# A change to a kernel

A Trainium2 kernel in raw Bass. Each change is traced through the code before it is run; then its result is given, and at the end why.

## The inputs

From the reference program:

~~~python
D_MODEL = 1024
BATCH = 1
SEQ = 512
DEPTH = 2
GRID_W = 64
CTX_LEN = 256
ATTN_HEADS = 4
ATTN_HEAD_DIM = 64
ATTN_V_DIM = 2 * ATTN_HEAD_DIM
ATTN_WIDTH = ATTN_HEADS * ATTN_V_DIM
QK_WIDTH = ATTN_HEADS * 2 * ATTN_HEAD_DIM
POOL_WINDOWS = (2, 4, 8, 16)
POOL_WIDTH = D_MODEL // 4
POOL_GROUP = POOL_WIDTH // len(POOL_WINDOWS)
CONV_WIDTH = D_MODEL // 4
CONV_KERNEL = 31
CONV_PAD = CONV_KERNEL // 2
MIX_WIDTH = ATTN_WIDTH + POOL_WIDTH + CONV_WIDTH
IN_WIDTH = 2 * QK_WIDTH + ATTN_WIDTH + POOL_WIDTH + 2 * CONV_WIDTH
SPLITS = (QK_WIDTH, 2 * QK_WIDTH, 2 * QK_WIDTH + ATTN_WIDTH,
          2 * QK_WIDTH + ATTN_WIDTH + POOL_WIDTH,
          2 * QK_WIDTH + ATTN_WIDTH + POOL_WIDTH + CONV_WIDTH)
FFN_HIDDEN = ((8 * D_MODEL + 3 * 256 - 1) // (3 * 256)) * 256
ROPE_THETA = 10000.0
EPS = 1e-6
BLOCK_Q = 128
DEPTH_2 = 1
V_HEAD_DIM = 128
QK_NOPE_DIM = 128
QK_ROPE_DIM = 64
Q_LORA_RANK = 256
KV_LORA_RANK = 256
MLA_HEADS = D_MODEL // (2 * V_HEAD_DIM)
def setup_inputs(seed=0):
    out = dict(first_inputs(seed))
    for name, value in second_inputs(seed + 1).items():
        if name != "x":
            out[name + "_2"] = value
    return out
def setup_inputs(seed=0):
    import zlib
    import numpy as np
    out = dict(_drawn_inputs(seed))
    spreads = {}
    factors = {'b_mod': 3.061,
     'norm1_g': 8.0,
     'q_norm_g': 8.0,
     'k_norm_g': 8.0,
     'lambda_q1': 6.71,
     'lambda_k1': 8.0,
     'lambda_q2': 27.064,
     'lambda_k2': 2.846,
     'subln_g': 46.277,
     'pool_scale': 8.0,
     'conv_dw_b': 64.0,
     'conv_ln_g': 64.0,
     'conv_ln_b': 64.0,
     'norm2_g': 6.446,
     'ctx_2': 6.376,
     'c_ctx_2': 2.701,
     'b_mod_2': 2.929,
     'g_norm_mix_2': 4.187,
     'g_norm_ffn_2': 16.298,
     'g_q_norm_2': 24.841,
     'w_uq_2': 3.503,
     'g_kv_norm_2': 24.499,
     'lb_fwd_2': 8.0,
     'lb_bwd_2': 8.0,
     'g_hgrn_norm_2': 44.445}
    for name, (base, spread) in spreads.items():
        noise = np.random.default_rng([zlib.crc32(name.encode()), seed]).standard_normal(out[name].shape)
        drawn = base * np.exp(spread * noise) if base else spread * noise
        out[name] = __import__('jax').numpy.asarray(drawn.astype(out[name].dtype))
    for name, factor in factors.items():
        out[name] = (out[name] * factor).astype(out[name].dtype)
    return out
~~~

## The kernel

This version passes the check below. Parts that the changes do not touch are left out, as marked.

~~~python
import math
from contextlib import ExitStack
import numpy as np
import concourse.bass as bass
from concourse import mybir
F32 = mybir.dt.float32
F32R = mybir.dt.float32r
I32 = mybir.dt.int32
ALU = mybir.AluOpType
ACT = mybir.ActivationFunctionType
AXX = mybir.AxisListType.X
P = 128
D = 1024
KD = D // P
LAT, CTX = 512, 256
TOK = LAT + CTX
GRID_W = 64
EPS = 1e-6
THETA = 10000.0
HEADS = 4
DH = 64
# ... lines 22 to 32 left out
CHUNK = 64
NCH = TOK // CHUNK
NCH_LAT = LAT // CHUNK
# ... lines 36 to 40 left out
C_ID, C_ONE, C_BLK, C_SWA, C_SWB, C_MF, C_MB, C_INVI, C_INVE, C_EPS, C_N = (
    0, 128, 256, 384, 512, 640, 768, 896, 898, 930, 932)
def constants():
# ... lines 44 to 50 left out
    same = i[:, None] // CHUNK == i[None] // CHUNK
    c[:, C_MF:C_MF + P] = same & (i[:, None] <= i[None])
    c[:, C_MB:C_MB + P] = same & (i[:, None] >= i[None])
    for t in range(2):
        for half in range(2):
            w = WINDOWS[2 * t + half]
            rows = slice(64 * half, 64 * half + 64)
            c[rows, C_INVI + t] = np.float32(1.0 / w)
            left = [min(w, j + w - w // 2) for j in range(WPAD)]
            right = [min(w, WPAD - j + w // 2) for j in range(WPAD)]
            c[rows, C_INVE + 16 * t:C_INVE + 16 * t + 16] = (w / np.array(left + right)).astype(np.float32)
# ... lines 62 to 64 left out
    row, col = (tok // GRID_W).astype(np.float32), (tok % GRID_W).astype(np.float32)
    freq = (THETA ** (-np.arange(0, 32, 2, dtype=np.float32) / 32)).astype(np.float32)
    ang = np.concatenate([row[:, None] * freq, col[:, None] * freq], 1).astype(np.float32).T
# ... lines 68 to 87 left out
def program(nc, a, out, layers=3):
# ... lines 89 to 100 left out
    for l in range(3):
        us = []
        for h in range(HEADS):
            if l == 2:
                us += [dict(h=h, q=q * P, i=q, last=q == 3, k0=0, nk=TOK, g0=0, gw=LAT) for q in range(4)]
                continue
            us += [dict(h=h, q=q * P, i=q % 2, last=q % 2 == 1, k0=0, nk=TOK, g0=q // 2 * 2 * P, gw=2 * P)
                   for q in range(4)]
            if l == 0:
                us += [dict(h=h, q=LAT + q * P, i=q, last=q == 1, k0=LAT, nk=CTX, g0=LAT, gw=CTX) for q in range(2)]
# ... lines 111 to 158 left out
    with ctx:
# ... lines 160 to 163 left out
        const = sb("const", [P, C_N])
# ... lines 165 to 254 left out
        g_masked = mod_flat[:, HEADS * TOK:HEADS * TOK + 1024].rearrange("p (d s) -> p d s", d=2)
# ... lines 256 to 275 left out
        g_q2 = [spare_x(0), spare_x(2)]
        g_k = [halves(g_later(2 * TOK, LAT)), spare_x(3)]
# ... lines 278 to 282 left out
        def at_token(buffer, t, width):
            return buffer[:, t // half, t % half:t % half + width]
        ffn_sg = xg
        ffn_h = sq
        ps = ctx.enter_context(nc.psum_tensor("ps", [P, 4096], F32))
        ident = const[:, C_ID:C_ID + P]
        ones = const[:, C_ONE:C_ONE + P]
        eps = const[:, C_EPS:C_EPS + 1]
# ... lines 291 to 328 left out
        g_turned, g_a, g_kn, g_ds, g_am, g_s, g_o, g_saved = (sem("g_turned"), sem("g_a"), sem("g_kn"), sem("g_ds"),
                                                              sem("g_am"), sem("g_s"), sem("g_o"), sem("g_saved"))
# ... lines 331 to 355 left out
        def pair_out(copy, m, at):
# ... lines 357 to 359 left out
            else:
                ins = copy(modc[:, l % 2, 4 * p:4 * p + 4, 0:1], ps[:, at:at + 4].unsqueeze(2))
# ... lines 362 to 367 left out
        def pair_save(copy, n):
            if turned_pair(n):
                (l, p), first = pair_in_block[n], turn_columns(n, 0, 0) % 1024
# ... lines 371 to 373 left out
                frm = frm[:, :, first:first + 2 * chains * P].rearrange("p r (e c q) -> p r e c q", e=2, c=chains)
# ... lines 375 to 397 left out
        def _(sp):
            sp.dma_start(const[:, :], a["const"]).then_inc(const_in, 16)
# ... lines 400 to 407 left out
            def load_pair(m):
# ... lines 409 to 414 left out
                for ring in range(2):
                    cols = slice(512 * p + 256 * ring, 512 * p + 256 * ring + 256)
                    sp.dma_start(mod_w[:, ring, :].rearrange("p (k n) -> p k n", n=256),
                                 w_mod[l][:, cols].rearrange("(k p) n -> p k n", p=P)).then_inc(mod_landed, 16)
                cols = slice(512 * p, 512 * p + 512)
                sp.dma_start(mod_bias[0:1, :, :], b_mod[l][cols].rearrange("(o s n) -> o s n", o=1, s=2)
# ... lines 421 to 430 left out
            if layers > 2:
                late = load_after[base_ffn[0] + 36]
                assert late == [(2, 0)]
                del load_after[base_ffn[0] + 36]
                load_after[base_out[1] + 3] = late
# ... lines 436 to 446 left out
            def load_in(l, b):
# ... lines 448 to 455 left out
                for first, width in pieces:
                    src = w_in[l][:, first:first + width].rearrange("(k p) n -> p k n", p=P)
# ... lines 458 to 463 left out
            def load_cols(n, s, weights, cols, k):
                sp.wait_ge(lo_ready, n - 1)
                to = raw[:, s, 0:k * 256].rearrange("p (k n) -> p k n", n=256)
                src = weights[:, cols].rearrange("(k p) n -> p k n", p=P)
# ... lines 468 to 479 left out
            for l in range(layers):
# ... lines 481 to 499 left out
                for b in range(4):
                    load_cols(base_out[l] + b, b % 2, w_out[l], slice(256 * b, 256 * b + 256), KD)
# ... lines 502 to 517 left out
                for b_up, b_down, g0, g in ffn_blocks(l):
                    for i in range(g):
# ... lines 520 to 523 left out
                        cols = slice((g0 + i) * P, (g0 + i) * P + P)
                        for half, weights in ((0, w_gate[l]), (128, w_up[l])):
                            sp.dma_start(to[:, :, half:half + 128],
                                         weights[:, cols].rearrange("(k p) n -> p k n", p=P)
                                         ).then_inc(w_landed[s], 16)
                        load_pairs_after(n)
                    for b in range(4):
                        load_cols(b_down + b, b % 2, w_down[l][g0 * P:(g0 + g) * P, :], slice(256 * b, 256 * b + 256), g)
# ... lines 532 to 547 left out
        def token_columns(pe, at, square, tiles, first, last):
            for j in range(tiles):
                ins = pe.matmul(ps[:, at + j:at + j + 1], square[:, P * j:P * j + P], ones[:, 0:1],
                                start=first and j == 0, stop=last, skip_group_check=True)
# ... lines 552 to 556 left out
        def spread(engine, to, root, tiles):
            to, root = to.rearrange("p (j f) -> p j f", f=P), root.unsqueeze(2).to_broadcast([P, tiles, P])
# ... lines 559 to 572 left out
        def attention_pe(pe, l, scores, values):
            us, nc_ = units[l], comps[l]
            def score(u, c):
# ... lines 576 to 581 left out
                for k0, kw in pieces:
                    for j, (q, keys) in enumerate(terms):
                        ins = pe.matmul(ps[:, at + k0:at + k0 + kw], q, keys(v["k0"] + k0, kw),
                                        start=(j == 0), stop=(j == len(terms) - 1))
                ins.then_inc(at_s, 1)
            def turn(u, step):
# ... lines 588 to 593 left out
                first, end = turn_steps(us[u])[step]
                for k in range(first, end):
                    at = TURN_AT + P * (k - first)
                    ins = pe.transpose(ps[:, at:at + P], probs[:, u % 2, 0, P * k:P * k + P], ident)
                ins.then_inc(at_t, 1)
            def times_v(u):
# ... lines 600 to 606 left out
                for k in range(nk):
                    ins = pe.matmul(ps[:, PV_AT:PV_AT + gw], values(us[u]["k0"] // P + k, us[u]["h"]), probs_t[:, k, 0:gw],
# ... lines 609 to 624 left out
        def attention_act(act, l, output, saved=None):
# ... lines 626 to 635 left out
            def copy_turned(u, step):
# ... lines 637 to 641 left out
                (first, end), i = turn_steps(us[u])[step], us[u]["i"]
                act.activation(probs_t[:, first:end, P * i:P * i + P],
                               ps[:, TURN_AT:TURN_AT + P * (end - first)].rearrange("p (k q) -> p k q", q=P), ACT.Copy
# ... lines 645 to 689 left out
        def q_hi(h, q0, q1):
            if h == 3:
                return swap_hi[:, 2 * TOK + q0:2 * TOK + q1] if q1 <= LAT else far_hi[:, 3 * TOK + q0 - LAT:3 * TOK + q1 - LAT]
            return (swap_hi, sq_hi[:, 0, :], far_hi)[h][:, q0:q1]
        def k_hi(h, k0, k1):
            base = (swap_hi[:, TOK:2 * TOK], sq_hi[:, 1, :], far_hi[:, TOK:2 * TOK], far_hi[:, 2 * TOK:3 * TOK])[h]
            return base[:, k0:k1]
# ... lines 697 to 715 left out
        def double_pe(pe, l, values, before_last):
            us = units[l]
            def score(u):
                v = us[u]
                h, q0 = v["h"], v["q"]
# ... lines 721 to 724 left out
                def product(c, j, k0, k1):
                    rows = slice(DH * c, DH * c + DH)
                    q = (qk_lo[:, h, q0:q0 + P] if j == 1 else q_hi(h, q0, q0 + P))[rows, :]
                    k = (qk_lo[:, 4 + h, k0:k1] if j == 2 else k_hi(h, k0, k1))[rows, :]
                    at = double_at(u, v, c) + k0 - v["k0"]
                    return pe.matmul(ps[:, at:at + k1 - k0], q, k, start=(j == 0), stop=(j == 2))
                if v["nk"] == TOK:
# ... lines 732 to 737 left out
                    pe.wait_ge(at_tail, 16 * l + 4 * h + q0 // P + 1)
# ... lines 739 to 745 left out
            def turn(u):
# ... lines 747 to 749 left out
                for step, (first, end) in enumerate(turn_steps(us[u])):
                    if step and pv_number(l, u):
                        pe.wait_ge(at_saved, pv_number(l, u))
                    for k in range(first, end):
# ... lines 754 to 756 left out
            def times_v(u):
# ... lines 758 to 763 left out
                for k in range(nk):
                    ins = pe.matmul(ps[:, PV2_AT:PV2_AT + 256], values(us[u]["k0"] // P + k, us[u]["h"]),
# ... lines 766 to 789 left out
        def double_act(act, l, output, saved, before_last, before_save):
# ... lines 791 to 802 left out
            def copy_turned(u):
# ... lines 804 to 807 left out
                for step, (first, end) in enumerate(turn_steps(us[u])):
                    act.wait_ge(at_t, turn_number(l, u) + step + 1)
                    act.activation(probs_t[:, first:end, to:to + P],
                                   ps[:, TURN_AT + P * first:TURN_AT + P * end].rearrange("p (k q) -> p k q", q=P), ACT.Copy
# ... lines 812 to 819 left out
            def first():
# ... lines 821 to 840 left out
            return first, rest
# ... lines 842 to 887 left out
                if n < base_ffn[l]:
                    return KD * 256
                for b_up, b_down, g0, g in ffn_blocks(l):
                    if n < b_down:
                        return KD * 256
                    if n < b_down + 4:
                        return g * 256
            return 0
        def norm_tokens(ni):
            return TOK if ni < 6 and ni % 2 == 0 else tok_all[min(ni // 2, 2)]
        def spans(width):
            return [(0, LAT), (LAT, CTX)] if width == TOK else [(0, LAT)]
        ORDER = [list(range(NCH_LAT, NCH)) + list(range(NCH_LAT)),
                 list(range(NCH - 1, NCH_LAT - 1, -1)) + list(range(NCH_LAT - 1, -1, -1))]
        STATE = [5, 6, 7, 0, 1, 2, 3, 4, 5, 6, 7]
        KEYS_AT, A_AT, O_AT = 1536, 2560, 3584
        def state_at(c):
            place = {8: 0, 9: 0, 10: 1, 11: 1, 0: 2, 1: 2, 2: 3, 3: 3}
            if c in place:
                return 1536 + 512 * (c % 2) + P * place[c]
            return {4: 3072, 6: 3200, 5: 2560, 7: 2688}[c]
        def first_piece(b):
            return sum(LAST_PIECES[:b])
        def piece_at(j):
            return 512 * (j % 3)
        NORM_SUMS_AT, WIDE_AT, Q_AT, ROPE_AT, K_SWAP_AT, Q_SWAP_AT = 3072, 512, (0, 1536, 2048, 2560), (3072, 3584), 2048, (0, 1536)
        def last_layer_pe(pe, products, block_ready, views):
            def project(b, weave):
                n, w = base_in[2] + b, in_width(2, b)
                wh, wl = views(n % 2, KD, w)
                early = [t[:, 0:early_floats(n)].rearrange("p (k n) -> p k n", n=w) for t in (early_hi, early_lo)]
                pe.wait_ge(lo_ready, n + 1)
                tiles = w // P
                for i in range(LAST_PIECES[b]):
                    j = first_piece(b) + i
                    pe.wait_ge(in_free, j - 2)
                    for t in (range(tiles) if i == tiles else [i]):
                        at, t0, tw = piece_at(j), 0, LAT
                        if i == tiles:
                            at, t0, tw = at + CTX * t, LAT, CTX
                        for k in range(KD):
                            if (i, k) in weave and (i < tiles or t == 0):
                                weave[i, k]()
                            is_early = n in early_blocks and (k + 1) * w <= EARLY
                            for r, (part, v) in enumerate(((0, h_hi), (0, h_lo), (1, h_hi))):
                                weight = (early[part] if is_early else (wh, wl)[part])[:, k, P * t:P * t + P]
                                ins = pe.matmul(ps[:, at:at + tw], weight, v[:, k, t0:t0 + tw],
                                                start=(k == 0 and r == 0), stop=(k == KD - 1 and r == 2))
                    if i + 1 < LAST_PIECES[b]:
                        ins.then_inc(in_tile, 1)
                ins.then_inc(gemm_done, 1)
            def project_values(b, weave):
                n = base_in[2] + b
                wh, wl = views(n % 2, KD, 256)
                pe.wait_ge(lo_ready, n + 1)
                for t in range(TOK // P):
                    j = first_piece(b) + t // 2
                    if t % 2 == 0:
                        pe.wait_ge(in_free, j - 2)
                    if t in weave:
                        weave[t]()
                    at = piece_at(j) + 256 * (t % 2)
                    for k in range(KD):
                        for i, (w, v) in enumerate(((wh, h_hi), (wh, h_lo), (wl, h_hi))):
                            ins = pe.matmul(ps[:, at:at + 256], v[:, k, P * t:P * t + P], w[:, k, :],
                                            start=(k == 0 and i == 0), stop=(k == KD - 1 and i == 2))
                    if t in (1, 3):
                        ins.then_inc(in_tile, 1)
                ins.then_inc(gemm_done, 1)
            def keys(e):
                h, d = e // 2, e % 2
                pe.wait_ge(g_kl, e + 1)
                if e >= 1:
                    pe.wait_ge(g_kn, e)
                for t in range(TOK // P):
                    ins = pe.transpose(ps[:, KEYS_AT + P * t:KEYS_AT + P * t + P], g_l[d][:, P * t:P * t + P], ident)
                ins.then_inc(g_turned, 1)
                pe.wait_ge(g_qk, e + 1)
                pe.wait_ge(g_q2q, e + 1)
                if e >= 1:
# ... lines 968 to 979 stand in the diff
                pe.wait_ge(g_kn, e + 1)
                pe.wait_ge(g_am, e + 1)
                pe.wait_ge(in_free, first_piece(4 * (h // 2) + 3) + 3)
                if e >= 1:
                    pe.wait_ge(g_s, e)
                for c in ORDER[d][:-1]:
                    rows = slice(CHUNK * (c % 2), CHUNK * (c % 2) + CHUNK)
                    ins = pe.matmul(ps[:, state_at(c):state_at(c) + P], g_n[rows, P * (c // 2):P * (c // 2) + P],
                                    v_h[rows, c // 2, P * h:P * h + P], start=True, stop=True)
                ins.then_inc(g_ds, 1)
                if d == 0 and h >= 1:
                    pe.wait_ge(g_saved, h)
                for t in range(LAT // P):
                    pe.matmul(ps[:, O_AT + P * t:O_AT + P * t + P], v_h[:, t, P * h:P * h + P],
                              g_masked[:, d, P * t:P * t + P], start=(d == 0 and t == 0), stop=False,
                              skip_group_check=True)
            def states(e):
                d = e % 2
                pe.wait_ge(g_s, e + 1)
                pe.wait_ge(g_q1q, e + 1)
                for j in range(3, 11):
                    c = ORDER[d][j + 1]
                    ins = pe.matmul(ps[:, O_AT + CHUNK * c:O_AT + CHUNK * c + CHUNK],
                                    g_state[:, P * STATE[j]:P * STATE[j] + P],
                                    at_token(g_q1[d], CHUNK * c, CHUNK), start=False, stop=(d == 1 and j == 10),
                                    skip_group_check=True)
                ins.then_inc(g_o, 1)
            def latent_sums():
                pe.wait_ge(l_sq, 3)
                for i, tiles in enumerate((LAT // P, TOK // P)):
                    for t in range(2):
                        ins = token_columns(pe, NORM_SUMS_AT + 4 * i, l_square[i][:, t, :], tiles, t == 0, t == 1)
                ins.then_inc(l_ss, 1)
            n = base_in[2]
            block_ready(n, n % 2, n // 2)
            products(n, KD, 256, spans(TOK), h_hi, h_lo, lambda k: pe.wait_ge(n_h, KD * 4 + k + 1), None, None,
                     lambda s, t, t0: 1024 + CTX * t if t0 else 512 * t)
            project(1, {})
            project(2, {})
            project_values(3, {4: lambda: keys(0)})
            for b in range(4, 10):
                e = b - 4
                if b == 7:
                    project_values(b, {1: lambda: chunks(e), 3: lambda: states(e), 5: lambda: keys(e + 1)})
                elif LAST_PIECES[b] == 3:
                    project(b, {(0, 3): lambda: chunks(e), (1, 4): lambda: states(e), (2, 2): lambda: keys(e + 1)})
                else:
                    project(b, {(0, 2): lambda: chunks(e), (1, 1): lambda: states(e), (1, 4): lambda: keys(e + 1)})
            def last_chunks():
                pe.wait_ge(l_std, 1)
                chunks(7)
            project(B_KPE, {(0, 1): lambda: chunks(6), (1, 3): lambda: states(6)})
            project(B_HG, {(0, 0): latent_sums, (0, 4): lambda: keys(7)})
            project(B_HG + 1, {(0, 4): last_chunks})
            project(B_HG + 2, {(0, 5): lambda: states(7)})
            pe.wait_ge(uq_in, 96)
            for h in range(HEADS):
                if h == 0:
                    pe.wait_ge(in_free, first_piece(14))
                for k in range(2):
                    ins = pe.matmul(ps[:, Q_AT[h]:Q_AT[h] + LAT], w_uq[:, k, P * h:P * h + P], cq[:, k, :],
                                    start=(k == 0), stop=(k == 1))
                ins.then_inc(l_up, 1)
            pe.wait_ge(l_spread, 1)
            turn_wide(pe, WIDE_AT, l_root, TOK // P).then_inc(l_wide, 1)
            pe.wait_ge(g_saved, HEADS)
            for j in range(2):
                for k in range(2):
                    cols = w_uq[:, k, 512 + P * j:512 + P * j + P]
                    ins = pe.matmul(ps[:, ROPE_AT[j]:ROPE_AT[j] + LAT], cols, cq[:, k, :], start=(k == 0), stop=(k == 1))
                ins.then_inc(l_up, 1)
            pe.wait_ge(l_taken, HEADS)
            for t0, tw in spans(TOK):
                ins = pe.matmul(ps[:, K_SWAP_AT + t0:K_SWAP_AT + t0 + tw], const[:, C_SWB:C_SWB + P], kpe[:, t0:t0 + tw],
                                start=True, stop=True)
            ins.then_inc(l_swap, 1)
            for j in range(2):
                pe.wait_ge(l_taken, 5 + j)
                ins = pe.matmul(ps[:, Q_SWAP_AT[j]:Q_SWAP_AT[j] + LAT], const[:, C_SWB:C_SWB + P], q_rope[:, j, :],
                                start=True, stop=True)
# ... lines 1060 to 1072 left out
            for t in range(TOK // P):
                pe.wait_ge(l_taken, 7 + t)
                for k in range(2):
                    cols = w_ukv[:, k, :].rearrange("p (h n) -> p h n", n=256)[:, :, P:256]
                    ins = pe.matmul(ps[:, 1024 * (t % 4):1024 * (t % 4) + 512], ckv[:, k, P * t:P * t + P], cols,
# ... lines 1078 to 1080 left out
            def scores(u, c):
                half = slice(64 * (u["h"] % 2), 64 * (u["h"] % 2) + 64)
                return [(q_nope[:, u["h"], u["q"]:u["q"] + P], lambda k0, kw: k_nope[:, u["h"], k0:k0 + kw]),
                        (q_rope[half, u["h"] // 2, u["q"]:u["q"] + P], lambda k0, kw: kpe[half, k0:k0 + kw])]
# ... lines 1085 to 1093 left out
        def last_layer_act(act, next_hi, split_hi):
# ... lines 1095 to 1137 left out
            def exponentials(e):
# ... lines 1139 to 1146 left out
                act.activation(g_q2[d], g_centred, ACT.Exp).then_inc(g_e2, 1)
                act.activation(g_k[d], g_centred, ACT.Exp, scale=-1.0).then_inc(g_e2, 1)
# ... lines 1149 to 1188 left out
            evacuate(B_HG + 1, 0)
            next_hi(base_in[2] + B_HG + 1)
            evacuate(B_HG + 2, 0)
            save_head(HEADS - 1)
            evacuate(B_HG + 2, 1)
            next_hi(base_in[2] + B_HG + 2)
            for h in range(HEADS):
                act.wait_ge(l_up, h + 1)
                act.activation(q_nope[:, h, :], ps[:, Q_AT[h]:Q_AT[h] + LAT], ACT.Copy, scale=q_scale).then_inc(l_taken, 1)
            for j in range(2):
                act.wait_ge(l_up, 5 + j)
                act.activation(q_rope[:, j, :], ps[:, ROPE_AT[j]:ROPE_AT[j] + LAT], ACT.Copy, scale=q_scale).then_inc(l_taken, 1)
            for h in range(HEADS):
                act.wait_ge(l_up, 9 + h)
                act.activation(k_nope[:, h, :], ps[:, 1024 * h:1024 * h + TOK], ACT.Copy).then_inc(l_taken, 1)
            for t in range(TOK // P):
                act.wait_ge(l_up, 13 + t)
                act.activation(v_l[:, t, :], ps[:, 1024 * (t % 4):1024 * (t % 4) + 512], ACT.Copy).then_inc(l_taken, 1)
            attention_act(act, 2, lambda u: o_mla[:, u["h"], :])
            act.wait_ge(g_saved, HEADS)
            for h in range(HEADS):
                act.activation(mix_sq[h], hq[:, h, :], ACT.Square).then_inc(m_sq, 1)
            act.wait_ge(at_saved, pv_base[2] + 4)
            for h in range(HEADS):
                act.activation(h_hi[:, h, 0:LAT], o_mla[:, h, :], ACT.Copy).then_inc(m_hi, 1)
            act.wait_ge(m_ss, 5)
            act.activation(n_root[:, 0:16], ps[:, SUM_AT:SUM_AT + 16], ACT.Sqrt, bias=eps, scale=1.0 / P).then_inc(m_std, 1)
            act.wait_ge(m_inv, 5)
            for h in range(HEADS):
                spread(act, mix_sq[h], n_root[:, 4 * h:4 * h + 4], 4).then_inc(m_spread, 1)
            for h in range(HEADS):
                act.wait_ge(m_f, h + 1)
                act.activation(h_hi[:, 4 + h, 0:LAT], mix_out[:, h % 2, :], ACT.Copy).then_inc(m_hi, 1)
        def last_layer_dve(dve, link):
            for d, r in enumerate((A_LBF, A_LBB)):
                ins = dve.tensor_tensor(lb[:, d, 1, :], col_a[:, r:r + 4], col_a[:, r + 4:r + 8], ALU.subtract)
            ins.then_inc(lb_diff, 1)
            dve.wait_ge(lb_ready, 1)
            link(dve.tensor_scalar(lb[:, :, 1, :], lb[:, :, 0, :], -1.0, 1.0, ALU.mult, ALU.add))
            def gates(i):
                d, g = i % 2, i // 2
                dve.wait_ge(in_free, first_piece(4 * g + d) + 3)
                for h in (2 * g, 2 * g + 1):
                    f = f_pair(d, g)[:, h % 2, :]
                    ins = dve.tensor_scalar(f, f, lb[:, d, 1, h:h + 1], lb[:, d, 0, h:h + 1], ALU.mult, ALU.add)
                link(ins)
                dve.tensor_scalar(k_pair(d, g), f_pair(d, g), -1.0, 1.0, ALU.mult, ALU.add).then_inc(g_f, 1)
            dve.wait_ge(mask_ready, 3)
            bcast = [P, NCH, CHUNK]
            chunks = g_sum.rearrange("p (c t) -> p c t", t=CHUNK)
            def gate_sums(e):
                h, d = e // 2, e % 2
                lf = f_pair(d, h // 2)[:, h % 2, :]
                ref, end = ((CHUNK // 2 - 1, CHUNK - 1), (CHUNK // 2, 0))[d]
                dve.wait_ge(g_lf, 2 * (h // 2) + d + 1)
                if e:
                    dve.wait_ge(g_tl, e)
                    dve.wait_ge(g_el, e)
                if d == 0:
                    ins = dve.tensor_tensor_scan(g_sum, g_mask, lf, 0.0, ALU.mult, ALU.add)
                else:
                    ins = dve.tensor_tensor_scan(g_sum[:, ::-1], g_mask, lf[:, ::-1], 0.0, ALU.mult, ALU.add)
                link(ins)
                dve.tensor_copy(g_last, chunks[:, :, end:end + 1].squeeze(2)).then_inc(g_b, 1)
                link(dve.tensor_copy(g_ref, chunks[:, :, ref:ref + 1].squeeze(2)))
                centred = g_centred.rearrange("p a (c t) -> p a c t", t=CHUNK)
                per = half // CHUNK
                for a in range(2):
                    ins = dve.tensor_tensor(centred[:, a, :, :], chunks[:, per * a:per * a + per, :],
                                            g_ref[:, per * a:per * a + per].unsqueeze(2).to_broadcast([P, per, CHUNK]), ALU.subtract)
                ins.then_inc(g_t, 1)
            def scale_keys(e):
                h, d = e // 2, e % 2
                k = k_pair(d, h // 2)[:, h % 2, :]
                dve.wait_ge(g_e2, 2 * e + 2)
                dve.tensor_tensor(g_k[d], g_k[d], k[:, 0:LAT].rearrange("p (a t) -> p a t", t=half), ALU.mult).then_inc(g_qk, 1)
                dve.wait_ge(g_el, e + 1)
                dve.tensor_tensor(g_l[d], g_l[d], k, ALU.mult).then_inc(g_kl, 1)
            def mask_scores(e):
                d = e % 2
# ... lines 1269 to 1281 stand in the diff
                if e >= 1:
                    dve.wait_ge(g_o, e)
                for j, c in enumerate(ORDER[d][:-1]):
                    to = g_state[:, P * STATE[j]:P * STATE[j] + P]
                    ds = ps[:, state_at(c):state_at(c) + P]
                    if j == 0:
                        ins = dve.tensor_copy(to, ds)
                    else:
                        frm = g_state[:, P * STATE[j - 1]:P * STATE[j - 1] + P]
                        ins = dve.scalar_tensor_tensor(to, frm, g_decay[d][:, c:c + 1], ds, ALU.mult, ALU.add)
                    if j < 10:
                        link(ins)
                ins.then_inc(g_s, 1)
            gates(0)
            gates(1)
            for e in range(-1, ED):
                if e + 1 < ED:
                    gate_sums(e + 1)
                if e >= 0:
                    chain(e)
                if e + 1 < ED:
                    scale_keys(e + 1)
                    if e in (1, 2):
                        gates(e + 1)
                    mask_scores(e + 1)
            dve.wait_ge(l_std, 1)
            link(dve.reciprocal(n_root[:, 0:10], n_root[:, 0:10]))
            spread(dve, l_root, n_root[:, 4:10], TOK // P).then_inc(l_spread, 1)
            dve.wait_ge(l_wide, 1)
            for t in range(2):
                ins = dve.tensor_tensor(ckv[:, t, :], ckv[:, t, :], ps[:, WIDE_AT:WIDE_AT + TOK], ALU.mult)
            ins.then_inc(l_norm, 1)
            dve.wait_ge(rot_in, 32)
            dve.wait_ge(l_swap, 1)
            dve.tensor_tensor(l_tmp[:, 0:TOK], ps[:, K_SWAP_AT:K_SWAP_AT + TOK], rot[:, 1, :], ALU.mult).then_inc(l_norm, 1)
            link(dve.tensor_tensor(kpe[:, :], kpe[:, :], rot[:, 0, :], ALU.mult))
            dve.tensor_tensor(kpe[:, :], kpe[:, :], l_tmp[:, 0:TOK], ALU.add).then_inc(l_norm, 1)
            for j in range(2):
                dve.wait_ge(l_up, 7 + j)
                dve.wait_ge(l_norm, 3)
                link(dve.tensor_tensor(l_tmp[:, 0:LAT], ps[:, Q_SWAP_AT[j]:Q_SWAP_AT[j] + LAT], rot[:, 1, 0:LAT], ALU.mult))
                link(dve.tensor_tensor(q_rope[:, j, :], q_rope[:, j, :], rot[:, 0, 0:LAT], ALU.mult))
                ins = dve.tensor_tensor(q_rope[:, j, :], q_rope[:, j, :], l_tmp[:, 0:LAT], ALU.add)
                ins.then_inc(l_turned, 1)
                dve.wait_ge(l_turned, j + 1)
            attention_dve(dve, 2, link, None)
            dve.wait_ge(m_std, 5)
            dve.reciprocal(n_root[:, 0:16], n_root[:, 0:16]).then_inc(m_inv, 1)
            for h in range(HEADS):
                dve.wait_ge(m_hi, 16 + h + 1)
                dve.tensor_tensor(h_lo[:, h, 0:LAT], o_mla[:, h, :], h_hi[:, h, 0:LAT].bitcast(F32), ALU.subtract
                                  ).then_inc(m_lo, 1)
            for h in range(HEADS):
                dve.wait_ge(m_turned, 8 + h + 1)
                dve.scalar_tensor_tensor(hq[:, h, :], hq[:, h, :], col_a[:, A_GHN:A_GHN + 1], ps[:, 512 * h:512 * h + LAT],
                                         ALU.mult, ALU.mult).then_inc(m_o, 1)
            for h in range(HEADS):
                dve.wait_ge(m_o, 8 + HEADS)
                if h >= 2:
                    dve.wait_ge(m_lo, 16 + 4 + h - 1)
                dve.tensor_tensor(mix_out[:, h % 2, :], hq[:, h, :], hg[:, h, :], ALU.mult).then_inc(m_f, 1)
                dve.wait_ge(m_hi, 16 + 5 + h)
                dve.tensor_tensor(h_lo[:, 4 + h, 0:LAT], mix_out[:, h % 2, :], h_hi[:, 4 + h, 0:LAT].bitcast(F32), ALU.subtract
                                  ).then_inc(m_lo, 1)
        @block.gpsimd
        def _(pool):
            def split_early_lo(n):
                some = early_floats(n)
                if some < block_floats(n):
                    pool.wait_ge(early_hi_ready, early_number(n))
                else:
                    pool.wait_ge(hi_ready, n + 1)
                for at in range(0, some, PIECE):
                    end = min(some, at + PIECE)
                    ins = pool.tensor_tensor(early_lo[:, at:end], raw[:, n % 2, at:end], early_hi[:, at:end].bitcast(F32),
                                             ALU.subtract)
                if some == block_floats(n):
                    ins.then_inc(lo_ready, 1)
            def split_lo(n, s, floats):
                if n in early_blocks:
# ... lines 1362 to 1380 left out
            for l in range(layers):
# ... lines 1382 to 1391 left out
                if l == 2:
                    pool.wait_ge(p_rot, 8)
                    link(pool.memset(g_mask, 1.0))
                    pool.memset(g_mask.rearrange("p (c t) -> p c t", t=CHUNK)[:, :, 0:1], 0.0).then_inc(mask_ready, 1)
                    pool.wait_ge(mod_saved, pairs_saved(pair_order[-1]))
                    for d in range(2):
                        pool.memset(g_masked[:, d, :], 0.0).then_inc(mask_ready, 1)
                def gate_products(e):
# ... lines 1400 to 1404 left out
                    pool.tensor_tensor(g_tail.rearrange("p (c t) -> p c t", t=CHUNK),
                                       g_last.unsqueeze(2).to_broadcast([P, NCH, CHUNK]),
                                       g_sum.rearrange("p (c t) -> p c t", t=CHUNK), ALU.subtract).then_inc(g_tl, 1)
                    pool.wait_ge(g_e2, 2 * e + 1)
                    pool.wait_ge(in_free, first_piece(4 * (h // 2) + 2) + 2)
                    pool.tensor_tensor(g_q2[d], g_q2[d], q, ALU.mult).then_inc(g_q2q, 1)
                    pool.tensor_tensor(g_q1[d], g_q1[d], q, ALU.mult).then_inc(g_q1q, 1)
                def windows(t):
# ... lines 1413 to 1424 left out
                    for win, rows in ((win_a, slice(0, 64)), (win_b, slice(64, 128))):
                        for first, length in ((POOL_LAT, LAT), (POOL_CTX, CTX))[:len(parts[l])]:
                            for side, at in ((0, first), (8, first + length - WPAD)):
                                edge = win[rows, at:at + WPAD]
                                fac = const[rows, C_INVE + 16 * t + side:C_INVE + 16 * t + side + WPAD]
                                link(pool.tensor_tensor(edge, edge, fac, ALU.mult))
                    link(pool.tensor_copy(win_b[0:64, :], win_a[0:64, :]))
                    share = const[:, C_INVI + t:C_INVI + t + 1]
                    for first, length in ((POOL_LAT, LAT), (POOL_CTX, CTX))[:len(parts[l])]:
                        inner = slice(first, first + length)
                        link(pool.tensor_tensor(win_b[:, inner], win_b[:, inner], share.to_broadcast([P, length]), ALU.mult))
# ... lines 1436 to 1461 left out
        def _(act):
# ... lines 1463 to 1521 left out
            rows = [("norm1_g", A_N1, 16), ("norm2_g", A_N2, 16), ("subln_g", A_SUB, 2), ("pool_scale", A_PS, 4),
# ... lines 1523 to 1526 left out
            for name, r, k in rows:
# ... lines 1528 to 1544 left out
            for l in range(layers):
# ... lines 1546 to 1555 left out
                else:
# ... lines 1557 to 1559 left out
                    def roots(j):
# ... lines 1561 to 1563 left out
                        act.activation(qk_root[:, 2 * j:2 * j + 2, 0:tiles, :],
                                       ps[:, at:at + 4 * tiles].rearrange("p (t j c) -> p t j c", t=2, c=2), ACT.Sqrt,
                                       bias=const[:, C_EPS + 1:C_EPS + 2] if j < 2 else eps,
                                       scale=1.0 if j < 2 else 1.0 / DH).then_inc(p_std, 1)
                    def spread_root(i):
# ... lines 1569 to 1571 left out
                        act.activation(qk_sq[:, i % 2, :].rearrange("p (j c d) -> p j c d", c=2, d=DH),
                                       qk_root[:, i, :, :].unsqueeze(3).to_broadcast([P, TOK // P, 2, DH]), ACT.Copy
# ... lines 1574 to 1594 left out
                    def root_of_heads(first, end, number):
                        act.wait_ge(m_arg, 2 * l + number)
                        root = n_root[:, tiles * first:tiles * end]
# ... lines 1598 to 1714 left out
        def _(dve):
# ... lines 1716 to 1742 left out
            def norm(ni, gain, mods_needed):
                T = norm_tokens(ni)
                l, which = ni // 2, ni % 2
                if ni < 6:
                    dve.wait_ge(mod_saved, mods_needed)
                    c = len(spans(T))
                    link(dve.scalar_tensor_tensor(gscale[:, :, 0:c], modc[:, l % 2, 24 * which + 8:24 * which + 16, 0:c], 1.0,
                                                  col_a[:, gain:gain + KD].unsqueeze(2).to_broadcast([P, KD, c]),
# ... lines 1751 to 1755 left out
                dve.tensor_copy(n_wide[:, 0:tiles, :], n_root[:, 0:tiles].unsqueeze(2).to_broadcast([P, tiles, P])
# ... lines 1757 to 1780 left out
            def pair_steps(m, lo, hi):
# ... lines 1782 to 1785 left out
                for step in range(lo, hi):
                    part = 1 - step % 2 if both else 0
                    tile = step // chains
                    w, to = mod_w[:, :, 256 * tile:256 * tile + 256], mod_part(slice(0, 2), part, both)
# ... lines 1790 to 1847 left out
            for l in range(layers):
# ... lines 1849 to 1852 left out
                else:
# ... lines 1854 to 1865 left out
                    def rotate(j):
                        dve.wait_ge(p_swap[j % 2], 32 * (2 * l + j // 2 + 1))
                        other, tiles = qk_swap[:, j % 2, :, :], qk[:, 2 * j:2 * j + 2, 0:LAT]
                        dve.tensor_tensor(other, other, rot[:, 1:2, 0:LAT].to_broadcast([P, 2, LAT]), ALU.mult)
                        link(dve.tensor_tensor(tiles, tiles, rot[:, 0:1, 0:LAT].to_broadcast([P, 2, LAT]), ALU.mult))
# ... lines 1871 to 1939 left out
                    def head_args(first, end, number, at):
                        dve.wait_ge(m_ss, 2 * l + number)
                        cols = slice(tiles * first, tiles * end)
                        dve.tensor_tensor(n_root[:, cols], sums_eps[:, cols], ps[:, at:at + tiles * (end - first)], ALU.add
                                          ).then_inc(m_arg, 1)
                    def head_inverse(first, end, number):
                        dve.wait_ge(m_std, 2 * l + number)
                        root = n_root[:, tiles * first:tiles * end]
# ... lines 1948 to 2030 left out
        def _(pe):
# ... lines 2032 to 2094 left out
            def products(n, k_tiles, width, sp_, hi, lo, k_ready=None, then=None, order=None, place_at=None, ni=None,
# ... lines 2096 to 2099 left out
                early = [t[:, 0:early_floats(n)].rearrange("p (k n) -> p k n", n=width) for t in (early_hi, early_lo)]
                def weight(part, k, cols):
                    if n in early_blocks and (k + 1) * width <= EARLY:
                        return early[part][:, k, cols]
                    return (wh, wl)[part][:, k, cols]
                def step(t, at_k, k):
                    cols = slice(t * P, min(width, t * P + P))
                    m = cols.stop - cols.start
                    for j, (part, v) in enumerate(((0, hi), (0, lo), (1, hi))):
                        for t0, tw in sp_:
                            at = place_at(s, t, t0) if place_at else 2048 * s + 1024 * t + t0
                            shared = bool(k_ready and place_at and t and t0)
                            ins = pe.matmul(ps[0:m, at:at + tw], weight(part, k, cols),
# ... lines 2113 to 2137 left out
            def products_nat(s, width, tiles, first, between=None, among=None):
                wh, wl = views(s, KD, width)
                for t in range(tiles):
                    rows = slice(t * P, t * P + P)
                    for k in range(KD):
                        for j, (w, v) in enumerate(((wh, h_hi), (wh, h_lo), (wl, h_hi))):
                            ins = pe.matmul(ps[:, first + width * t:first + width * (t + 1)], v[:, k, rows],
# ... lines 2145 to 2173 left out
            for l in range(layers):
# ... lines 2175 to 2178 left out
                else:
                    def head_sum(j, number):
# ... lines 2181 to 2195 left out
                        ins = pe.matmul(ps[:, to:to + 2], qk_ring[j][:, t, P * k:P * k + P],
                                        const[:, C_BLK:C_BLK + P:DH], start=True, stop=True)
                        if number == 2 * tiles - 1:
                            ins.then_inc(p_ss, 1)
                    def query_sums(j):
                        def among(t, k):
                            if (t, k) >= (0, 4):
                                first = KD * t + k - 4
                                head_sum(j, first)
                                if (t, k) == (1, 6):
                                    head_sum(j, first + 1)
# ... lines 2207 to 2218 left out
                    def over(lhs, src, at, t0, tw, first=True, last=True):
                        return pe.matmul(ps[:, at:at + tw], lhs, src(t0, tw), start=first, stop=last)
# ... lines 2221 to 2364 left out
def kernel(**inputs):
# ... lines 2366 to 2370 left out
    for name, table in zip(("const", "rot_a", "rot_b"), constants()):
# ... lines 2372 to 2379 left out
~~~

## The check

Each version is built for the chip and then run in the instruction-level simulator with its race detector on. The run must end, and the outputs must be finite and agree with the reference within bounds. A version can fail by a data race, a semaphore race, a deadlock, NaN or inf, wrong values, a read of memory that it has not written, or a refusal by the build. The simulator fills memory that was never written with NaN and refuses most reads of bytes that still belong to an earlier tile.

## Change 1, to the kernel above

~~~diff
--- before.py
+++ after.py
@@ -968,12 +968,12 @@
                     pe.wait_ge(g_am, e)
                 mid = CHUNK // 2
                 early, late = (0, mid) if d == 0 else (mid, 0)
-                for c in range(NCH_LAT):
-                    row, at = CHUNK * (c % 2), A_AT + CHUNK * (c // 2)
-                    for q0, k0, kw in ((late, 0, CHUNK), (early, early, mid)):
-                        ins = pe.matmul(ps[row + k0:row + k0 + kw, at + q0:at + q0 + mid],
-                                        at_token(g_k[d], CHUNK * c + k0, kw), at_token(g_q2[d], CHUNK * c + q0, mid),
-                                        start=True, stop=True)
+                for t in range(LAT // P):
+                    to = ps[:, A_AT + P * t:A_AT + P * t + P].rearrange("p (c q) -> p c q", q=CHUNK)
+                    k, q = (at_token(v[d], P * t, P).rearrange("p (c q) -> p c q", q=CHUNK) for v in (g_k, g_q2))
+                    twice = k[:, :, early:early + mid].unsqueeze(2).to_broadcast([P, 2, 2, mid])
+                    for q0, kk in ((late, at_token(g_k[d], P * t, P)), (early, twice)):
+                        ins = pe.matmul(to[:, :, q0:q0 + mid], kk, q[:, :, q0:q0 + mid], start=True, stop=True)
                 ins.then_inc(g_a, 1)
             def chunks(e):
                 h, d = e // 2, e % 2
@@ -1269,13 +1269,10 @@
                 dve.wait_ge(g_a, e + 1)
                 if e >= 2:
                     dve.wait_ge(g_o, e - 1)
-                for hf in range(2):
-                    rows, cols = slice(CHUNK * hf, CHUNK * hf + CHUNK), slice(CHUNK * hf, CHUNK * hf + CHUNK)
-                    at = (C_MF, C_MB)[d] + CHUNK * hf
-                    mask = const[rows, at:at + CHUNK].bitcast(I32).unsqueeze(1).to_broadcast([CHUNK, 4, CHUNK])
-                    ins = dve.copy_predicated(g_masked[rows, d, :].rearrange("p (t s) -> p t s", s=P)[:, :, cols], mask,
-                                              ps[rows, A_AT:A_AT + 256].rearrange("p (t s) -> p t s", s=CHUNK))
-                ins.then_inc(g_am, 1)
+                at = (C_MF, C_MB)[d]
+                mask = const[:, at:at + P].bitcast(I32).unsqueeze(1).to_broadcast([P, LAT // P, P])
+                dve.copy_predicated(g_masked[:, d, :].rearrange("p (t s) -> p t s", s=P), mask,
+                                    ps[:, A_AT:A_AT + LAT].rearrange("p (t s) -> p t s", s=P)).then_inc(g_am, 1)
             def chain(e):
                 d = e % 2
                 dve.wait_ge(g_ds, e + 1)
~~~

### Trace

1. Inventory. Hunk 1, in `keys(e)`: eight chunk trips of two matmuls become four tile trips of two. Reads `g_k[d]` and `g_q2[d]`. Writes `ps` from `A_AT` = 2560, now 512 columns instead of 256. `g_a` is still raised once. Hunk 2, in `mask_scores(e)`: two half-partition `copy_predicated` calls become one over [128, 4, 128]. Reads `const` at `C_MF` or `C_MB` and `ps[:, 2560:3072]`, writes `g_masked[:, d, :]`, raises `g_am` once.

2. Slices of keys and queries. `at_token` returns `buffer[:, t // half, t % half:t % half + width]`. `per = half // CHUNK` with two halves over LAT = 512 gives half = 256. Trips: t=0 gives half 0, 0:128. t=1 gives half 0, 128:256. t=2 gives half 1, 0:128. t=3 gives half 1, 128:256. No slice of width 128 crosses a half. Each rearranges to [128, 2, 64].

3. Shapes, late matmul. The stationary is [128, 128] and the moving operand `q[:, :, q0:q0 + 32]` is [128, 2, 32], 64 columns. The output `to[:, :, q0:q0 + 32]` is 128 partitions by 2 by 32. M = 128 and N = 64 agree on both sides. The output lies inside 128 columns of bank 5.

4. Shapes, early matmul. `k[:, :, early:early + mid]` is [128, 2, 32], `unsqueeze(2)` makes [128, 2, 1, 32], and the broadcast makes [128, 2, 2, 32]. That is 128 stationary columns, with column 64c + 32r + m holding key `early + m` of chunk c. It has three free dimensions plus the partition dimension. The Trainium skill describes an operand as one start address with step and count pairs in a 4-D layout, with partitions taken from dim 0. Dim 0 is untouched here, so the zero step is just one more element step. The skill does not forbid a zero step on a stationary operand, nor does it state one as measured; this leaves a small open build risk.

5. Are the duplicated rows harmful? Take d=0: early = 0, queries 0..31. Partitions 64c+0..31 hold keys 0..31, which is correct. Partitions 64c+32..63 hold the same keys again, where keys 32..63 should stand. The mask `same & (i <= j)` with i in 32..63 and j in 0..31 is false, so none is copied. Take d=1: early = 32, late = 0, queries 32..63. Now r=1 puts keys 32..63 at partitions 64c+32..63, correct. The r=0 rows at 0..31 meet queries 32..63, and `i >= j` is false. Both directions close on the mask lines.

6. Cross-chunk products. A tile's matmul also scores keys of chunk 0 against queries of chunk 1. `same = i[:, None] // CHUNK == i[None] // CHUNK` removes those. The mask slice is now the full 128 columns from `C_MF` = 640 or `C_MB` = 768, ending at 768 and 896, and both blocks are exactly 128 wide. Partition index is key and column index is query, as before: the old block on `rows`, `at + CHUNK * hf` was the diagonal of this same matrix.

7. Could an unmasked product overflow? The old split avoided early queries against late keys, where both exponentials are large. Does the new one form that pair? The late queries, whose centred exponents are at or below zero, meet all keys. The early queries meet only early keys, through `twice`. So large meets large nowhere, across chunks included. A late query with a late key of the other chunk has a factor at most one beside a large key factor, as the old same-chunk late pair already did. Values there are finite if both inputs are in moderate range, and the predicate discards them. The exact input range cannot be formed here, so a small doubt remains.

8. PSUM coverage. Late covers columns 32..63 (d=0) of each 64, early the other 32, both on all 128 partitions. Four tiles give 2560..3071, so DVE reads no unwritten word. On d=1 the halves swap and still cover everything.

9. Written bits. Both matmuls use `start=True, stop=True` in one bank. The second start clears the bits of the first over that bank and quadrants, but the Trainium skill's PSUM page says that data stays and only accumulation depends on the bits. No later matmul accumulates in bank 5: state products there also start afresh. The accumulating O group is at 3584, bank 7, outside the zero region.

10. Is 2816..3071 free? `state_at` gives 1536..2559 for most chunks, 3072 and 3200 for 4 and 6, 2560 and 2688 for 5 and 7. Keys occupy 1536..2303, pieces 0..1535, norm sums start at 3072. `Q_AT[3]` = 2560 is written after `chunks(7)` has waited `g_am` 8. No live tenant of the added columns appears. Earlier-layer users are partly left out; at keys(0) PE has passed the `n_h` waits and several `in_free` waits, and the same bank was already being written there.

11. Order in bank 5. keys(0): scores raise `g_a` to 1, DVE waits 1, then `g_am` becomes 1, and `chunks(0)` waits 1 before writing state 5. keys(1) follows `states(0)`, which waits `g_s` 1, so DVE has finished reading the states. Middle, e=3: PE waits `g_am` 3 and follows states(2), which waited `g_s` 3. Last, e=7: it follows states(6) with `g_s` 7. PE and DVE are never in the bank together.

12. Completion of the one increment. `ins.then_inc(g_a, 1)` sits on the early matmul of t=3. The skill states that matmuls complete in program order, so all eight are done. On DVE, the single predicated copy carries `g_am` itself, so the former reliance on the second of two instructions disappears.

13. Destination. `g_masked` is 1024 columns split as d=2, so `[:, d, :]` is 512 and rearranges to [128, 4, 128]. Off-diagonal zeros come from the Pool memsets, and `dve.wait_ge(mask_ready, 3)` counts one mask and both memsets. Who still reads it? chunks(e-2) on PE, and `g_o` at e-1 (for e=2, 1; for e=7, 6) is raised by states(e-2), issued later on PE. That closes the wider write. The copy has one PSUM tensor input, 4-byte elements and SBUF operands all at partition 0.

14. Input order for `keys`: `g_qk` e+1 and `g_q2q` e+1 are waited before the matmuls and cover whole `g_k[d]` and `g_q2[d]`. The overwrite two heads later is in left-out lines, but `g_a` still rises only after the last read, so its meaning is unchanged.

15. Weighing. The riskiest new access is the wide predicated read of bank 5 with wrong or cross-chunk scores; it closes on `same & (i[:, None] <= i[None])` and its mirror, plus full coverage by the eight matmuls. What remains open is whether the builder takes the zero-step, three-free-dimension stationary. No printed line turns it away. The forecast is a pass.

Verdict before the run: it passes the check (chance of passing: 84 in 100).

### Result

The version was refused by the build.

~~~text
AssertionError: matmul: the stationary operand (lhsT) lowers to [[3584, 128], [64, 2], [0, 2], [1, 32]], which must be a [K, M] pattern with exactly one free dimension (got 4 dims including the partition dim); slice or rearrange lhsT so its free dims merge (the compiler back end: "RHS AP can only have one free dimension")
  line 1019, in last_layer_pe: project_values(3, {4: lambda: keys(0)})
  line 948, in project_values: weave[t]()
  line 1019, in <lambda>: project_values(3, {4: lambda: keys(0)})
  line 976, in keys: ins = pe.matmul(to[:, :, q0:q0 + mid], kk, q[:, :, q0:q0 + mid], start=True, stop=True)
~~~

## Trying a fix

Step 15 left this risk open: `twice` is the refused lhsT, whose `[64, 2], [0, 2], [1, 32]` cannot merge into one free dimension. A repair needs plain stationary slices; repeating late queries in the moving operand, then overwriting early blocks, supplies them, and full PSUM coverage too, without a large-by-large product.

~~~diff
--- before.py
+++ after.py
@@ -970,9 +970,13 @@
                 early, late = (0, mid) if d == 0 else (mid, 0)
                 for t in range(LAT // P):
-                    to = ps[:, A_AT + P * t:A_AT + P * t + P].rearrange("p (c q) -> p c q", q=CHUNK)
-                    k, q = (at_token(v[d], P * t, P).rearrange("p (c q) -> p c q", q=CHUNK) for v in (g_k, g_q2))
-                    twice = k[:, :, early:early + mid].unsqueeze(2).to_broadcast([P, 2, 2, mid])
-                    for q0, kk in ((late, at_token(g_k[d], P * t, P)), (early, twice)):
-                        ins = pe.matmul(to[:, :, q0:q0 + mid], kk, q[:, :, q0:q0 + mid], start=True, stop=True)
+                    to = ps[:, A_AT + P * t:A_AT + P * t + P].rearrange("p (c r q) -> p c r q", r=2, q=mid)
+                    q = at_token(g_q2[d], P * t, P).rearrange("p (c q) -> p c q", q=CHUNK)
+                    twice = q[:, :, late:late + mid].unsqueeze(2).to_broadcast([P, 2, 2, mid])
+                    pe.matmul(to, at_token(g_k[d], P * t, P), twice, start=True, stop=True)
+                    for c in range(2):
+                        row = CHUNK * c + early
+                        at = A_AT + P * t + row
+                        ins = pe.matmul(ps[row:row + mid, at:at + mid], at_token(g_k[d], P * t + row, mid),
+                                        at_token(g_q2[d], P * t + row, mid), start=True, stop=True)
                 ins.then_inc(g_a, 1)
             def chunks(e):
~~~

Every stationary is now a contiguous slice of 128 or 32 columns. The first matmul fills all 128 columns; two 32 by 32 matmuls then overwrite the early blocks in program order. The mask discards every other wrong product. Output rows 0, 64, 32 and 96 were used before the change. The remaining risks are a builder rule against the zero step in the moving operand and a complaint about the overlapping starts. A pass is likely. Chance of passing: 82 in 100.

The patched version passed the check.

The run confirms that the builder takes plain stationary slices and a zero step in the moving operand, and that the overlapping writes pass the check; the patched version was not run on a chip. The patch cures the fault for the check. It keeps the single predicated copy and gives up the single early matmul per tile: twelve score matmuls, against eight in change 1 and sixteen before it. No other printed stationary needs mending.

## Why change 1 failed

The deciding rule comes from the builder's assertion, which also quotes the compiler back end: after the partition dimension, a matmul's stationary operand must merge into one free dimension. The late matmul met it, because `at_token(g_k[d], P * t, P)` is one unit-step run. Before the change every score stationary was such a run, `at_token(g_k[d], CHUNK * c + k0, kw)`, inside one half of the buffer.

On a chip. The build refuses this version, so no program exists and nothing reaches a chip.

The trace in hindsight. Step 4 went wrong. It derived the refused shape exactly, then let it through because the Trainium skill's 4-D operand layout has room for it. That page gives the general encoding of an operand; the builder holds a matmul's stationary operand to a narrower form. The patched version shows the difference between the roles: a zero step with three free dimensions passes in the moving operand. Step 4 called the point "a small open build risk", and step 15 repeated it as the one point open, yet the verdict put the chance of passing at 84.

The printed code hinted at the limit: the stationary operands in the printed passing matmuls, such as `v_h[:, t, P * h:P * h + P]` and `w_uq[:, k, P * h:P * h + P]`, have one free dimension, while the printed broadcasts feed elementwise instructions.

Step 9 says that no later matmul accumulates in bank 5, but the `w_uq` product with k=1 accumulates at `Q_AT[3]` = 2560; its group opens with its own start, so the conclusion stands. Step 14 places the overwrite of `g_k[d]` two heads later and in left-out lines. With `h, d = e // 2, e % 2` the buffer is reused at e+2, which is the next head, and the writes in `exponentials(e)` are printed; the lines before them are what is left out.

To carry over. When a change builds a matmul's stationary operand by rearranging or broadcasting (outside `DoubleRow`), write out its step and count pairs and check that everything after the partition dimension merges into one free dimension; the general 4-D operand layout does not settle it.
